# A change to a kernel

A Trainium2 kernel in Tile. Each change is traced through the code before it is run; then its result is given, and at the end why.

## The inputs

From the reference program:

~~~python
D_MODEL = 1024
BATCH = 1
SEQ = 256
DEPTH = 2
N_HEADS = 8
N_KV_HEADS = 2
HEAD_DIM = 64
Q_PER_KV = N_HEADS // N_KV_HEADS
ATTN_WIDTH = N_HEADS * HEAD_DIM
KV_WIDTH = N_KV_HEADS * HEAD_DIM
N_BRANCH = 3
CMP_LEN = 32
CMP_STRIDE = 16
CMP_HIDDEN = 128
SEL_LEN = 64
SEL_TOPK = 16
N_LOCAL_SEL = 2
WINDOW = 512
Q_BLOCK = 64
CONV_WIDTH = D_MODEL // 2
CONV_KERNEL = 31
MIX_WIDTH = ATTN_WIDTH + CONV_WIDTH
IN_WIDTH = ATTN_WIDTH + 6 * KV_WIDTH + N_HEADS * N_BRANCH + 2 * CONV_WIDTH
ROPE_THETA = 500000.0
ROPE_DIM = HEAD_DIM // 4
D_FF = 7 * D_MODEL // 2
N_EXPERTS = 8
TOP_K = 2
MOE_BLOCK = 128
EPS = 1e-6
GRID_W = 64
CTX_LEN = 256
N_MIXERS = 4
ROPE_THETA_2 = 10000.0
NEG_INF = -1e30
Q_BLOCK_2 = 128
D_FF_2 = -(-(8 * D_MODEL) // (3 * 256)) * 256
SWA_HEADS = D_MODEL // HEAD_DIM
SWA_KV_HEADS = 4
SWA_WINDOW = 128
NA_HEADS = D_MODEL // HEAD_DIM
NA_KH = 8
NA_KW = 16
NA_QCB = 16
NA_SLAB = 2 * NA_KW
POOL_WINDOWS = (2, 4, 8, 16)
POOL_GROUPS = len(POOL_WINDOWS)
def setup_inputs(seed=0):
    out = dict(first_inputs(seed))
    for name, value in second_inputs(seed + 1).items():
        if name != "x":
            out[name + "_2"] = value
    return out
def setup_inputs(seed=0):
    import zlib
    import numpy as np
    out = dict(_drawn_inputs(seed))
    spreads = {}
    factors = {'q_norm_g': 5.591,
     'k_norm_g': 4.055,
     'cmp_pos_k': 7.355,
     'conv_ln_b': 3.106,
     'b_ada_2': 6.117,
     'g_mix_2': 8.0,
     'g_ffn_2': 3.683,
     'swa_g_q_2': 8.0,
     'swa_g_k_2': 8.0,
     'swa_sink_2': 8.0,
     'na_g_q_2': 8.0,
     'na_g_k_2': 8.0,
     'na_rpb_2': 8.0}
    for name, (base, spread) in spreads.items():
        noise = np.random.default_rng([zlib.crc32(name.encode()), seed]).standard_normal(out[name].shape)
        drawn = base * np.exp(spread * noise) if base else spread * noise
        out[name] = jnp.asarray(drawn.astype(out[name].dtype))
    for name, factor in factors.items():
        out[name] = (out[name] * factor).astype(out[name].dtype)
    return out
~~~

## The kernel

This version passes the check below. Parts that the changes do not touch are left out, as marked.

~~~python
from contextlib import ExitStack
import math
import numpy as np
import concourse.bass as bass
import concourse.tile as tile
from concourse import mybir
F32 = mybir.dt.float32
F32R = mybir.dt.float32r
BF16 = mybir.dt.bfloat16
I32 = mybir.dt.int32
AF = mybir.ActivationFunctionType
OP = mybir.AluOpType
AX = mybir.AxisListType
PSUM = bass.MemoryType.PSUM
D = 1024
S = 256
HD = 64
EPS = 1e-6
# ... lines 19 to 23 left out
def _const_array():
    parts = []
    pos = 0
    def add(name, a):
        nonlocal pos
        a = np.asarray(a, np.float32).reshape(128, -1)
        CONST_COLS[name] = (pos, pos + a.shape[1])
        pos += a.shape[1]
# ... lines 32 to 47 left out
    kc = np.arange(64)
    add("namask", np.where((kc[None] >= cs[:, None]) & (kc[None] < cs[:, None] + 16), 0.0, NEG))
    add("d32", (np.arange(32)[None, :] == (p % 32)[:, None]).astype(np.float32))
    add("flip", (p[None, :] == (p // 64 * 64 + 63 - p % 64)[:, None]).astype(np.float32))
    f = (np.float32(10000.0) ** (-np.arange(16, dtype=np.float32) / np.float32(16))).astype(np.float32)
    rp = np.zeros((128, 2, 2, 2, 16), np.float32)
    for t in range(2):
        tok = t * 128 + p
        for a, ps in enumerate((tok // 64, tok % 64)):
            ang = (ps.astype(np.float32)[:, None] * f[None, :]).astype(np.float32)
            rp[:, t, 0, a] = np.cos(ang)
            rp[:, t, 1, a] = np.sin(ang)
    add("rope2", rp)
    iv = (np.float32(500000.0) ** (np.float32(-2.0) * np.arange(8, dtype=np.float32) / np.float32(16))).astype(np.float32)
    add("invf", np.broadcast_to(iv[None], (128, 8)))
    e = np.arange(8)
    add("before", np.broadcast_to((e[None, :] < e[:, None]).astype(np.float32).reshape(1, 64), (128, 64)))
    add("isscale", ((p % 48 // 8 == 1) | (p % 48 // 8 == 4)).astype(np.float32))
    add("above", np.where(p[None, :] > p[:, None], NEG, 0.0))
    add("below", np.where(p[None, :] < p[:, None], NEG, 0.0))
    add("tri", (p[:, None] < p[None, :]).astype(np.float32))
    return np.concatenate(parts, axis=1)
CONSTS = _const_array()
def bc(ap, shape):
    return ap.to_broadcast(shape)
class Net:
    def __init__(self, tc, ctx, a, out):
        self.tc = tc
        self.nc = tc.nc
        self.a = a
        self.out = out
        self.ctx = ctx
        P = lambda name, **kw: ctx.enter_context(tc.tile_pool(name=name, **kw))
        self.const = P("const", bufs=1)
        self.wp = P("weights", bufs=1)
        self.xp = P("resid", bufs=1)
        self.ps = P("psum", bufs=1, space=PSUM)
        self.small = P("small", bufs=3)
        self.dram = P("scratch", bufs=1, space=bass.MemoryType.DRAM)
    def acc(self, name="acc"):
        return self.ps.tile([128, 512], F32, tag="acc", bufs=4, name=name)
    def mm(self, name="mm", dt=F32):
        return self.ps.tile([128, 512], dt, tag="mm", bufs=4, name=name)
    def slab(self, src, nk, n, name="w"):
        nc = self.nc
        res = []
        for k0 in range(0, nk, 4):
            raw = self.wp.tile([128, 4, 512], F32, tag="raw", bufs=self.nraw, name=name + "_raw")
            kk = min(4, nk - k0)
            nc.sync.dma_start(raw[:, :kk, :n], src[k0 * 128:(k0 + kk) * 128, :].rearrange("(k p) n -> p k n", p=128))
            for i in range(0, kk, 2):
                hi = self.wp.tile([128, 2, 512], F32R, tag="whi", bufs=self.nhi, name=name + "_hi")
                lo = self.wp.tile([128, 2, 512], F32R, tag="wlo", bufs=self.nhi, name=name + "_lo")
                nc.scalar.activation(hi[:, :, :n], raw[:, i:i + 2, :n], AF.Copy)
                nc.vector.tensor_tensor(lo[:, :, :n], raw[:, i:i + 2, :n], hi[:, :, :n].bitcast(F32), op=OP.subtract)
                for k in range(2):
                    res.append((hi[:, k, :n], lo[:, k, :n]))
        return res
    def slab256(self, src, name="w"):
        nc = self.nc
        raw = self.wp.tile([128, 4, 512], F32, tag="raw", bufs=self.nraw, name=name + "_raw")
        r = raw.rearrange("p a (b n) -> p (a b) n", b=2)
        nc.sync.dma_start(r, src.rearrange("(k p) n -> p k n", p=128))
        res = []
        for i in range(2):
            hl = [self.wp.tile([128, 2, 512], F32R, tag=tag, bufs=self.nhi, name=name + tag) for tag in ("whi", "wlo")]
            self.split(hl[0], hl[1], raw[:, 2 * i:2 * i + 2])
            hi, lo = (y.rearrange("p a (b n) -> p (a b) n", b=2) for y in hl)
            res += [(hi[:, k], lo[:, k]) for k in range(4)]
        return res
    def mm3(self, out, lh, ll, rh, rl, start, stop, **kw):
        mm = self.nc.tensor.matmul
        mm(out, lh, rh, start=start, stop=False, **kw)
        mm(out, lh, rl, start=False, stop=False, **kw)
        mm(out, ll, rh, start=False, stop=stop, **kw)
    def split(self, hi, lo, src):
        self.nc.scalar.activation(hi, src, AF.Copy)
        self.nc.vector.tensor_tensor(lo, src, hi.bitcast(F32), op=OP.subtract)
    def setup(self):
        nc, a, const = self.nc, self.a, self.const
# ... lines 128 to 134 stand in the diff
        self.identr = const.tile([128, 128], F32R, name="identr")
        nc.vector.tensor_copy(self.identr, self.ident)
        self.flipr = const.tile([128, 128], F32R, name="flipr")
        nc.vector.tensor_copy(self.flipr, c["flip"])
        self.identb = const.tile([128, 128], BF16, name="identb")
        nc.vector.tensor_copy(self.identb, self.ident)
        self.x = self.xp.tile([128, 2, D], F32, name="x")
# ... lines 142 to 147 stand in the diff
        tmp = z[:, 0:384]
        nc.sync.dma_start(tmp, a["consts"][:, cw:])
        for i, nm in enumerate(("above", "below", "tri")):
            t = const.tile([128, 128], BF16, name=nm + "b")
            nc.vector.tensor_copy(t, tmp[:, i * 128:(i + 1) * 128])
            setattr(self, nm + "b", t)
        self.onesb = const.tile([128, 128], BF16, name="onesb")
        nc.vector.memset(self.onesb, 1.0)
        self.mean512 = const.tile([128, 128], F32, name="mean512")
        nc.vector.memset(self.mean512, 1.0 / 512)
        rows = z[:, 384:512]
        nc.vector.memset(rows, 0.0)
        r = 0
        self.col = {}
        self.col_at = {}
        self.cols = const.tile([128, 128], F32, name="cols")
        def add(key, src, n):
            nonlocal r
            nc.sync.dma_start(rows[r:r + n, :], src)
            self.col[key] = self.cols[:, r:r + n]
            self.col_at[key] = r
            r += n
        for l in range(2):
            for nm in ("conv_b", "conv_ln_g", "conv_ln_b"):
                add((nm, l), a[nm][l].rearrange("(k p) -> k p", p=128), 4)
        add("c", a["c_2"].rearrange("o (k p) -> (o k) p", p=128), 8)
        add("cc", a["c_ctx_2"].rearrange("(k p) -> k p", p=128), 8)
        for l in range(2):
            for nm in ("cmp_pos_k", "cmp_pos_v"):
                n = 16
                for h in range(2):
                    nc.sync.dma_start(rows[r:r + n, h * 64:(h + 1) * 64], a[nm][l][h * 16:(h + 1) * 16, :])
                self.col[(nm, l)] = self.cols[:, r:r + n]
                r += n
        add(("attn_norm_g", 1), a["attn_norm_g"][1].rearrange("(k p) -> k p", p=128), 8)
        add(("ffn_norm_g", 0), a["ffn_norm_g"][0].rearrange("(k p) -> k p", p=128), 8)
        assert r <= 128
        pt = self.mm()
        nc.tensor.transpose(pt[:, :128], rows, self.ident)
        nc.vector.tensor_copy(self.cols, pt[:, :128])
        cwr = z[:62, 512:1024]
        nc.sync.dma_start(cwr, a["conv_w"].rearrange("l k c -> (l k) c"))
        taps = z[:, 0:256].rearrange("p (l j k) -> p l j k", l=2, j=4)
        nc.gpsimd.memset(taps[:, :, :, 31:], 0.0)
        for j in range(4):
            pt = self.mm()
            nc.tensor.transpose(pt[:, :62], cwr[:, j * 128:(j + 1) * 128], self.ident[:62, :62])
            nc.vector.tensor_scalar(taps[:, :, j, :31], pt[:, :62].rearrange("p (l k) -> p l k", l=2), 0.5, None, op0=OP.mult)
        self.wcol = const.tile([128, 2, 4, 4, 8], F32, name="wcol")
        for q in range(4):
            for r in range(4):
                nc.vector.tensor_copy(self.wcol[32 * r:32 * r + 32, :, :, q, :].rearrange("p l j g -> p (l j) g"),
                                      taps[32 * q:32 * q + 32, :, :, r::4].rearrange("p l j g -> p (l j) g"))
        self.cin = self.dram.tile([2, 4, 128, 288], F32, name="cin")
        self.rope_tables(z[:, 1024:])
        self.ada_setup()
    def rope_tables(self, z):
        nc, a, const = self.nc, self.a, self.const
        pi = const.tile([128, 3], I32, name="pos_i")
        nc.vector.memset(pi, 0)
        pos = a["positions"]
        nc.sync.dma_start(pi[:, 0:2], pos.rearrange("o (t p) -> p (o t)", p=128))
        for h in range(2):
            nc.sync.dma_start(pi[15 * h:15 * h + 15, 2:3],
                                bass.AP(tensor=pos.tensor, offset=pos.offset + 31, ap=[[16, 15], [1, 1]]))
        pf = const.tile([128, 3], F32, name="pos_f")
        nc.vector.tensor_copy(pf, pi)
        z = z[:, :120].rearrange("p (i a f) -> p i a f", i=5, a=3)
        ang = z[:, 4]
        nc.vector.tensor_tensor(ang, bc(pf[:, :, None], [128, 3, 8]), bc(self.c["invf"][:, None, :], [128, 3, 8]),
                                op=OP.mult)
        self.rope1 = const.tile([128, 2, 3, 8], F32, name="rope1")
        two_pi = 2 * math.pi
        c1 = 6.28125
        c2 = float(np.float32(np.round((two_pi - c1) * 2 ** 21) / 2 ** 21))
        c3 = two_pi - c1 - c2
        magic = 1.5 * 2 ** 23
        for i, shift in ((0, 0.25), (1, 0.0)):
            n, r = z[:, 2 * i], z[:, 2 * i + 1]
            nc.vector.tensor_scalar(n, ang, 1 / two_pi, shift, op0=OP.mult, op1=OP.add)
            nc.vector.tensor_scalar(n, n, magic, None, op0=OP.add)
            nc.vector.tensor_scalar(n, n, magic, None, op0=OP.subtract)
            nc.vector.scalar_tensor_tensor(r, n, -c1, ang, op0=OP.mult, op1=OP.add)
            nc.vector.scalar_tensor_tensor(r, n, -c2, r, op0=OP.mult, op1=OP.add)
            nc.vector.scalar_tensor_tensor(r, n, -c3, r, op0=OP.mult, op1=OP.add)
            if i == 0:
                nc.vector.tensor_scalar(r, r, math.pi / 2, None, op0=OP.add)
# ... lines 235 to 245 stand in the diff
        e.tensor_tensor(t, r, r, op=OP.mult)
        e.tensor_tensor(t, t, v, op=OP.mult)
        if e is self.nc.vector:
            e.scalar_tensor_tensor(u, t, -10.0 / 3.0, t, op0=OP.add, op1=OP.mult)
            e.scalar_tensor_tensor(r, u, 5.0, r, op0=OP.add, op1=OP.mult)
            e.scalar_tensor_tensor(t, r, -27.0 / 1024.0, r, op0=OP.mult, op1=OP.mult)
            e.tensor_tensor(t, t, v, op=OP.mult)
            e.scalar_tensor_tensor(r, t, 0.5625, r, op0=OP.add, op1=OP.mult)
        else:
            e.tensor_scalar(u, t, 0.375, -1.25, op0=OP.mult, op1=OP.add)
            e.tensor_tensor(u, u, t, op=OP.mult)
            e.tensor_scalar(u, u, 1.875, None, op0=OP.add)
            e.tensor_tensor(r, r, u, op=OP.mult)
            e.tensor_tensor(t, r, r, op=OP.mult)
            e.tensor_tensor(t, t, v, op=OP.mult)
            e.tensor_scalar(t, t, -0.5, 1.5, op0=OP.mult, op1=OP.add)
            e.tensor_tensor(r, t, r, op=OP.mult)
    def row_rstd(self, x, pool):
        nc = self.nc
# ... lines 265 to 271 stand in the diff
            pool = pool or es.enter_context(self.tc.tile_pool(name="norm", bufs=1))
            for h, t0, a, b in srcs:
                xs = [pool.tile([128, D], F32, tag=tag, bufs=bufs, name="xs") for _ in range(2)]
# ... lines 275 to 281 stand in the diff
                    for i in range(2):
                        for t in range(2):
                            o = 256 * i + 128 * t
                            nc.tensor.transpose(pt[:, o:o + 128], xs[t][:, (k + i) * 128:(k + i + 1) * 128], self.ident)
                    dst = [z[:, k:k + 2, t0 * 128:t0 * 128 + 256] for z in (xh, xl)]
                    p2 = pt.rearrange("p (i t) -> p i t", i=2)
                    if b is None:
                        for i in range(2):
                            nc.scalar.activation(dst[0][:, i], p2[:, i], AF.Copy, scale=a[:, k + i:k + i + 1])
                            nc.vector.scalar_tensor_tensor(dst[1][:, i], p2[:, i], a[:, k + i:k + i + 1],
                                                           dst[0][:, i].bitcast(F32), op0=OP.mult, op1=OP.subtract)
                        continue
                    v = pool.tile([128, 2, 256], F32, tag="v", bufs=2, name="v")
                    for i in range(2):
                        if k % 4 == 0:
                            nc.scalar.activation(v[:, i], p2[:, i], AF.Identity, scale=a[:, k + i:k + i + 1],
                                                 bias=b[:, k + i:k + i + 1])
                        else:
                            nc.vector.tensor_scalar(v[:, i], p2[:, i], a[:, k + i:k + i + 1], b[:, k + i:k + i + 1],
                                                    op0=OP.mult, op1=OP.add)
                    self.split(dst[0], dst[1], v)
    def mcol(self, i, who, part):
        o = 48 * who + 8 * part
        return self.mcols[:, i, o:o + 8]
    def to_T(self, hi, lo, src, t, T=None):
        nc = self.nc
        for h in range(2):
            pt = self.mm("xt")
            for k in range(4):
                nc.tensor.transpose(pt[:, k * 128:(k + 1) * 128], src[:, (4 * h + k) * 128:(4 * h + k + 1) * 128],
                                    self.ident)
            v = pt.rearrange("p (k t) -> p k t", k=4)
            self.split(hi[:, 4 * h:4 * h + 4, t * 128:(t + 1) * 128], lo[:, 4 * h:4 * h + 4, t * 128:(t + 1) * 128], v)
    def brow(self, pool, src, n, tag, bufs=1, eng=None):
        t = pool.tile([128, n], F32, tag=tag, bufs=bufs, name=tag)
        (eng or self.nc.gpsimd).dma_start(t, bass.AP(tensor=src.tensor, offset=src.offset, ap=[[0, 128], [1, n]]))
        return t
    def head_rms(self, pool, v, gains, tag="hsq", bufs=1, eng="PP"):
        nc = self.nc
        H = v.shape[1]
        sq = pool.tile([128, H, HD], F32, tag=tag, bufs=bufs, name="hsq")
# ... lines 323 to 329 stand in the diff
            e[1].tensor_tensor(v[:, h0:h1], v[:, h0:h1], bc(g[:, None, :], [128, h1 - h0, HD]), op=OP.mult)
    def sigmoid_(self, out, x):
        nc = self.nc
        nc.scalar.activation(out, x, AF.Tanh, scale=0.5)
        nc.vector.tensor_scalar(out, out, 0.5, 0.5, op0=OP.mult, op1=OP.add)
    def mixer1(self, l):
        nc, a, tc = self.nc, self.a, self.tc
        P = 128
        x = self.x
        with ExitStack() as es:
            pool = es.enter_context(tc.tile_pool(name=f"mix{l}", bufs=1))
            if l == 0:
                g_row = self.brow(pool, a["attn_norm_g"][l], D, "s4", 3, nc.sync)
            xh = pool.tile([P, 8, S], F32R, tag="xh", name="xh")
            xl = pool.tile([P, 8, S], F32R, tag="xl", name="xl")
            w_in = a["w_in"][l]
            if l:
                self.norm_T(xh, xl, [(x, 0, self.col[("attn_norm_g", 1)], None)], pool, "s4", 3)
            for t in range(2 - 2 * l):
                r = self.row_rstd(x[:, t], pool)
                xs = pool.tile([P, D], F32, tag="s4", bufs=3, name="xs")
                nc.vector.scalar_tensor_tensor(xs, x[:, t], r, g_row, op0=OP.mult, op1=OP.mult)
                self.to_T(xh, xl, xs, t)
            mc = []
            pr = pool.tile([P, 2, 12, HD], F32, tag="pr", name="pr")
            cv = pool.tile([P, 2, 4, HD], F32, name="cv")
            v = pool.tile([P, 2, 2, 2, HD], F32, name="v")
            gt = pool.tile([P, 2, 24], F32, name="gates")
            w0 = self.slab(w_in[:, 512:1024], 8, 512, "wkv")
            for t, pt in enumerate(self.proj_tok(w0, xh, xl, range(2), 512)):
                nc.scalar.activation(cv[:, t].rearrange("p h d -> p (h d)"), pt[:, :256], AF.Copy)
                nc.vector.tensor_copy(pr[:, t, 8:10].rearrange("p h d -> p (h d)"), pt[:, 256:384])
                nc.vector.tensor_copy(v[:, t, 0].rearrange("p h d -> p (h d)"), pt[:, 384:512])
            if l == 0:
                self.setup2(pool.tile([P, 1152], F32, tag="rep2", bufs=1, name="setup"))
            qg = self.brow(pool, a["q_norm_g"][l], HD, "qg")
            kg = self.brow(pool, a["k_norm_g"][l].rearrange("b d -> (b d)"), 3 * HD, "kg")
            w0 = self.slab(w_in[:, 1024:1304], 8, 280, "wkw")
            for t, pt in enumerate(self.proj_tok(w0, xh, xl, range(2), 280)):
                nc.vector.tensor_copy(pr[:, t, 10:12].rearrange("p h d -> p (h d)"), pt[:, :128])
                nc.vector.tensor_copy(v[:, t, 1].rearrange("p h d -> p (h d)"), pt[:, 128:256])
                self.sigmoid_(gt[:, t], pt[:, 256:280])
            w0 = self.slab(w_in[:, 0:512], 8, 512, "wq")
            for t, pt in enumerate(self.proj_tok(w0, xh, xl, range(2), 512)):
                nc.scalar.activation(pr[:, t, 0:8].rearrange("p h d -> p (h d)"), pt, AF.Copy)
            fill = self.conv(l, pool, xh, xl, mc)
            def steps(i):
                for _ in range(self.pre[i]):
                    next(fill, None)
            kcT, vb = self.compress(l, pool, cv, kg)
            steps(0)
            qT = pool.tile([P, 8, S], F32R, name="qT")
            kT = pool.tile([P, 2, 2, 2, S], F32R, name="kT")
            for t in range(2):
                self.head_rms(pool, pr[:, t], [(0, 8, qg), (8, 10, kg[:, 64:128]), (10, 12, kg[:, 128:192])], "s4", 3)
                self.rope16(pool, pr[:, t], self.rope1[:, 0, t], self.rope1[:, 1, t], P)
                hl = pool.tile([P, 8, 2, HD], F32R, tag="s4", bufs=3, name="hl")
                self.split(hl[:, :, 0], hl[:, :, 1], pr[:, t, 0:8])
                for g in range(2):
                    pt = self.mm("qt", F32R)
                    for h in range(4):
                        nc.tensor.transpose(pt[:, h * P:(h + 1) * P], hl[:, 4 * g + h].rearrange("p a d -> p (a d)"),
                                            self.identr)
                    nc.scalar.activation(qT[:, 4 * g:4 * g + 4, t * P:(t + 1) * P],
                                         pt.bitcast(F32).rearrange("p (h t) -> p h t", h=4), AF.Copy)
                kl = pool.tile([P, 4, 2, 2, HD], F32R, tag="s4", bufs=3, name="kl")
                kk = pr[:, t, 8:12]
                self.split(kl[:, :, 0, 0], kl[:, :, 1, 0], kk)
                nc.gpsimd.tensor_copy(kl[:, :, :, 1], kl[:, :, :, 0].bitcast(F32))
                for br in range(2):
                    pt = self.mm("kt", F32R)
                    for i in range(4):
                        nc.tensor.transpose(pt[:, i * P:(i + 1) * P],
                                            kl[:, 2 * br + i // 2, i % 2].rearrange("p a d -> p (a d)"), self.identr)
                    nc.vector.tensor_copy(kT[:, :, :, br, t * P:(t + 1) * P],
                                          pt.bitcast(F32).rearrange("p (a b t) -> p a b t", a=2, b=2))
            yield 1
            steps(1)
            mah, mal = (pool.tile([P, 4, S], F32R, name="ma" + i) for i in "hl")
            pc = self.compressed(pool, qT, kcT, gt)
# ... lines 410 to 434 left out
    def compressed(self, pool, qT, kcT, gt):
# ... lines 436 to 439 left out
        for t in range(2):
# ... lines 441 to 450 left out
            mx = self.small.tile([P, 8], F32, tag="cmx", name="cmx")
# ... lines 452 to 455 left out
            sm = self.small.tile([P, 8], F32, tag="csm", name="csm")
# ... lines 457 to 473 left out
    def rope16(self, pool, v, cos, sin, np_):
        nc = self.nc
        H = v.shape[1]
        t1 = pool.tile([128, H, 8], F32, tag="ra", bufs=1, name="ra")[:np_]
        t2 = pool.tile([128, H, 8], F32, tag="rb", bufs=1, name="rb")[:np_]
        cb = bc(cos[:np_, None, :], [np_, H, 8])
        sb = bc(sin[:np_, None, :], [np_, H, 8])
# ... lines 481 to 487 left out
    def attn1_head(self, pool, h, kv, qT, kT, gt):
        nc = self.nc
        P = 128
        mx = self.small.tile([P, 2, 2], F32, tag="amx", name="amx")
        sm = self.small.tile([P, 2, 2], F32, tag="asm", name="asm")
# ... lines 493 to 527 left out
    def compress(self, l, pool, cv, kg):
        nc, a = self.nc, self.a
        P = 128
        R = pool.tile([P, 2, 16, 32], F32, name="cmpr")
        for t in range(2):
            pt = self.mm("cvt")
            for i in range(4):
                nc.tensor.transpose(pt[:HD, i * P:(i + 1) * P], cv[:, t, i], self.ident)
            src = pt[:HD].rearrange("p (a h n l) -> p a l h n", a=2, h=2, l=16)
            for i in range(2):
                dst = R[0:HD, i, :, :30].rearrange("p l (h n) -> p l h n", h=2)
                m = 8 if t == 0 else 7
                nc.vector.tensor_copy(dst[:, :, :, 8 * t:8 * t + m], src[:, i, :, :, :m])
                dst = R[HD:P, i, :, :30].rearrange("p l (h n) -> p l h n", h=2)
                if t == 0:
                    nc.vector.tensor_copy(dst[:, :, :, 0:7], src[:, i, :, :, 1:8])
                else:
                    nc.vector.tensor_copy(dst[:, :, :, 7:15], src[:, i, :, :, 0:8])
        nc.gpsimd.memset(R[:, :, :, 31:], 0.0)
        ph = self.mm("hid")
        for i, nm in enumerate(("k", "v")):
            nc.vector.tensor_copy(R[:, i, :, 30:31], self.col[("cmp_pos_" + nm, l)][:, :, None])
            src = a["cmp_w1_" + nm][l].rearrange("(u k d) h -> u d k h", u=2, d=HD)
            for k0 in (0, 8):
                w1 = pool.tile([P, 8, P], F32, tag="cw1", bufs=3, name="cw1")
                for u in range(2):
                    nc.sync.dma_start(w1[u * HD:(u + 1) * HD], src[u][:, k0:k0 + 8])
                for k in range(8):
                    q = 32 * (k % 4)
                    nc.tensor.matmul(ph[q:q + 32, i * P:(i + 1) * P], R[:, i, k0 + k, :], w1[:, k, :], start=k0 + k < 4,
                                     stop=k0 + k >= 12, tile_position=(0, q))
        part = pool.tile([P, 256], F32, tag="sg", bufs=1, name="hidp")
        nc.vector.tensor_copy(part, ph[:, :256])
        ph = self.mm("hid2")
        for i in range(2):
            nc.tensor.matmul(ph[:, i * 32:(i + 1) * 32], part[:, i * P:(i + 1) * P], self.c["d32"], start=True, stop=True)
        w2 = pool.tile([P, 3, HD], F32, name="cw2")
        for i, nm in enumerate("kvv"):
            nc.sync.dma_start(w2[:, i], a["cmp_w2_" + nm][l])
        hv = ph[:, :64].rearrange("p (i n) -> p i n", i=2)
        pos = self.small.tile([P, 2], F32, tag="cpos", name="cpos")
        nc.vector.tensor_copy(pos, hv[:, :, 30])
        hx = pool.tile([P, 2, 30], F32, name="cmphx")
        nc.vector.tensor_tensor(hx, hv[:, :, :30], bc(pos[:, :, None], [P, 2, 30]), op=OP.add)
        t1 = pool.tile([P, 2, 30], F32, name="cmpt1")
        nc.vector.tensor_tensor(t1, hx, hx, op=OP.mult)
        nc.vector.tensor_scalar(t1, t1, 0.044715, 1.0, op0=OP.mult, op1=OP.add)
        nc.vector.tensor_tensor(t1, t1, hx, op=OP.mult)
        nc.scalar.activation(t1, t1, AF.Tanh, scale=math.sqrt(2.0 / math.pi))
        nc.vector.tensor_scalar(t1, t1, 0.5, 0.5, op0=OP.mult, op1=OP.add)
        nc.vector.tensor_tensor(hx, hx, t1, op=OP.mult)
        pk = self.mm("kc")
        nc.tensor.matmul(pk[:30, :HD], hx[:, 0], w2[:, 0], start=True, stop=True)
        kc = pool.tile([P, 1, HD], F32, name="kc")
        nc.vector.tensor_copy(kc[:30, 0], pk[:30, :HD])
        self.head_rms30(pool, kc, kg[:, 0:64])
        self.rope16(pool, kc[:30], self.rope1[:, 0, 2], self.rope1[:, 1, 2], 30)
        kl = pool.tile([P, 2, 2, HD], F32R, name="kcl")
        self.split(kl[:30, 0, 0], kl[:30, 1, 0], kc[:30, 0])
        nc.vector.tensor_copy(kl[:30, :, 1], kl[:30, :, 0].bitcast(F32))
        pt = self.mm("kct", F32R)
        for i in range(2):
            nc.tensor.transpose(pt[:, i * 32:i * 32 + 30], kl[:30, i].rearrange("p a d -> p (a d)"), self.identr[:30, :30])
        kcT = pool.tile([P, 2, 2, 16], F32R, name="kcT")
        nc.gpsimd.memset(kcT.bitcast(F32), 0.0)
        nc.vector.tensor_copy(kcT[:, :, :, :15], pt[:, :64].bitcast(F32).rearrange("p (i n) -> p i n", i=2)[:, :, :30]
                              .rearrange("p i (h n) -> p i h n", h=2))
        gr = pool.tile([P, 4, 2, 16], F32, name="gvr")
        nc.vector.memset(gr[:, :, :, 15:], 0.0)
        for kv in range(2):
            nc.vector.tensor_copy(gr[:, 2 * kv:2 * kv + 2, :, :15].rearrange("p c j n -> p (c j) n"),
                                  bc(hx[:, 1, None, kv * 15:(kv + 1) * 15], [P, 4, 15]))
        pv = self.mm("vc")
        nc.tensor.matmul(pv[:, :P], gr.rearrange("p c j n -> p (c j n)"), w2[:, 1:3].rearrange("p j d -> p (j d)"), start=True,
                         stop=True)
        vf = pool.tile([P, P], F32, name="vcf")
        nc.vector.tensor_tensor(vf, pv[:, :P], self.c["blockdiag"], op=OP.mult)
        return kcT, vf
    def head_rms30(self, pool, kc, g):
        nc = self.nc
# ... lines 608 to 614 stand in the diff
        P = 128
        rep = pool.tile([P, 4, 288], F32, tag=f"rep{1 + j % 2}", bufs=1, name="rep")
        d = self.cin[l, j]
        nc.gpsimd.dma_start(bass.AP(tensor=d.tensor, offset=d.offset, ap=[[288, 4], [4 * 288, 32], [1, 288]]), hp[:, j])
        nc.gpsimd.dma_start(rep.rearrange("p q x -> p (q x)")[:, :1148],
                            bass.AP(tensor=d.tensor, offset=d.offset, ap=[[1, 4], [4 * 288, 32], [1, 1148]]))
        ws = pool.tile([P, 32, 32], F32, tag="s4", bufs=3, name="ws")
        nc.vector.tensor_tensor(ws, bc(self.wcol[:, l, j].rearrange("p q g -> p (q g)")[:, :, None], [P, 32, 32]),
                                bc(self.c["d32"][:, None, :], [P, 32, 32]), op=OP.mult)
        pt = self.mm("cv")
        for g in range(8):
            for q in range(4):
                nc.tensor.matmul(pt[32 * q:32 * q + 32, :S], ws[:, 8 * q + g, :], rep[:, q, 4 * g:4 * g + S],
                                 start=g == 0, stop=g == 7, tile_position=(0, 32 * q))
        nc.scalar.activation(y[:, j], pt[:, :S], AF.Identity, bias=self.col[("conv_b", l)][:, j:j + 1])
    def conv(self, l, pool, xh, xl, parts):
        nc = self.nc
        P = 128
        w_in = self.a["w_in"][l]
        hp = pool.tile([P, 4, 288], F32, name="hpad")
        nc.gpsimd.memset(hp[:, :, :30], 0.0)
        nc.gpsimd.memset(hp[:, :, 286:], 0.0)
        y = pool.tile([P, 4, S], F32, tag="pr", name="cy")
        for j in range(4):
            if j % 2 == 0:
                wa, wg = (self.slab256(w_in[:, o + 128 * j:o + 128 * j + 256], "wu") for o in (1304, 1816))
            pt = self.acc("glu")
            for o, w in ((0, wa), (256, wg)):
                for k in range(8):
                    js = slice(j % 2 * P, j % 2 * P + P)
                    self.mm3w(pt[:, o:o + S], w[k][0][:, js], w[k][1][:, js], xh[:, k, :], xl[:, k, :], k == 0, k == 7)
            sg = pool.tile([P, S], F32, tag="sg", bufs=1, name="sg")
            nc.scalar.activation(sg, pt[:, 256:512], AF.Tanh, scale=0.5)
            nc.vector.scalar_tensor_tensor(hp[:, j, 30:286], sg, 1.0, pt[:, 0:256], op0=OP.add, op1=OP.mult)
            yield
            if j:
                self.conv_taps(l, pool, hp, y, j - 1)
                yield
        self.conv_taps(l, pool, hp, y, 3)
        yield
        pm = self.mm("cmean")
        for j in range(4):
            nc.tensor.matmul(pm[:, :S], self.mean512, y[:, j], start=j == 0, stop=j == 3)
        nc.vector.tensor_tensor(y, y, bc(pm[:, None, :S], [P, 4, S]), op=OP.subtract)
        sq = pool.tile([P, 4, S], F32, tag="s4", bufs=3, name="csq")
        nc.scalar.activation(sq, y, AF.Square)
        pv = self.mm("cvar")
        for j in range(4):
            nc.tensor.matmul(pv[:, :S], self.mean512, sq[:, j], start=j == 0, stop=j == 3)
        rs = pool.tile([P, 4, S], F32, tag="s4", bufs=3, name="crs")
        nc.vector.tensor_scalar(rs[:, 1], pv[:, :S], EPS, None, op0=OP.add)
        self.rsqrt(rs[:, 0], rs[:, 1], rs[:, 2], rs[:, 3], nc.vector)
        rs = rs[:, 0]
        nc.vector.tensor_tensor(y, y, bc(rs[:, None, :], [P, 4, S]), op=OP.mult)
        for j in range(4):
            nc.vector.tensor_scalar(y[:, j], y[:, j], self.col[("conv_ln_g", l)][:, j:j + 1],
                                    self.col[("conv_ln_b", l)][:, j:j + 1], op0=OP.mult, op1=OP.add)
        nc.scalar.activation(sq, y, AF.Tanh, scale=0.5)
        nc.vector.tensor_scalar(sq, sq, 0.5, 0.5, op0=OP.mult, op1=OP.add)
        nc.vector.tensor_tensor(y, y, sq, op=OP.mult)
        mh, ml = (pool.tile([P, 4, S], F32R, tag=tag, name="mc" + tag) for tag in ("xh", "xl"))
        self.split(mh, ml, y)
        parts.append((mh, ml))
    def ffn_in(self, xh, xl, wg, wu, T, hh, hl, pool):
        nc = self.nc
        P = 128
        nj = wg[0][0].shape[-1] // P
        si = []
        for w in (wg, wu):
            per = 512 // T
            bk = [b[:, i * T:(i + 1) * T] for b in [self.mm("gu") for _ in range(0, nj, per)] for i in range(per)]
            for k in range(8):
                for j in range(nj):
                    js = slice(j * P, (j + 1) * P)
                    self.mm3w(bk[j], w[k][0][:, js], w[k][1][:, js], xh[:, k, :T], xl[:, k, :T], k == 0 and j % per == 0,
                              k == 7, skip_group_check=True)
            for j in range(nj):
                if w is wg:
                    si.append(pool.tile([P, T], F32, tag="silu", bufs=4, name="silu"))
                    nc.scalar.activation(si[j], bk[j], AF.Silu)
# ... lines 695 to 735 left out
    def moe(self):
# ... lines 737 to 740 left out
        with tc.tile_pool(name="moe", bufs=1) as pool:
            g_row = self.brow(pool, a["ffn_norm_g"][1], D, "s4", 3)
            th = pool.tile([P, 2, D], F32R, name="th")
            tl = pool.tile([P, 2, D], F32R, name="tl")
# ... lines 745 to 749 left out
            with tc.tile_pool(name="route", bufs=1) as rp:
                xh = rp.tile([P, 8, S], F32R, name="xh")
                xl = rp.tile([P, 8, S], F32R, name="xl")
                for t in range(2):
                    r = self.row_rstd(x[:, t], pool)
                    xs = pool.tile([P, D], F32, tag="s4", bufs=3, name="xs")
# ... lines 756 to 769 left out
    def overflow(self, th, tl, pos, gate, cnt):
# ... lines 771 to 776 left out
        with tc.If(most > P):
            with tc.tile_pool(name="over", bufs=1) as pool:
                no = pool.tile([P, 1], F32, name="no")
                nc.vector.memset(no, -1.0)
                with tc.For_i(0, NE, 1) as e:
# ... lines 782 to 810 left out
                    full = slice(0, D)
# ... lines 812 to 870 left out
        nc.vector.tensor_tensor(m64(eq), m64(eq), bc(self.c["before"][:, None, :], [P, 2, 64]), op=OP.mult)
# ... lines 872 to 898 left out
    def one_hot(self, oh, ohT, pos, e0):
        nc = self.nc
        P = 128
        n = pos.shape[2]
# ... lines 903 to 912 left out
    def experts(self, pool, th, tl, oh, ohT, gate):
# ... lines 914 to 955 left out
        def combine(e):
            yh = pool.tile([P, D], F32R, tag="yh", bufs=1, name="yh")
            yl = pool.tile([P, D], F32R, tag="yl", bufs=1, name="yl")
# ... lines 959 to 990 left out
    def ada_setup(self):
        nc, const = self.nc, self.const
        self.cond = const.tile([128, 8, 32], F32, name="cond")
        nc.gpsimd.memset(self.cond, 0.0)
        sg = const.tile([128, 16], F32, name="condsg")
# ... lines 996 to 1001 left out
        self.mod = self.dram.tile([2, 2, 6 * D], F32, name="mod")
        self.mcols = const.tile([128, 2, 96], F32, name="mcols")
        self.mparts = self.dram.tile([2, 4, 2, 6 * D], F32, name="mparts")
# ... lines 1005 to 1044 left out
    def mod_row(self, pool, i, who, part, tag, bufs):
        return self.brow(pool, self.mod[i, who, part * D:(part + 1) * D], D, tag, bufs)
# ... lines 1047 to 1053 left out
    def parts(self, pool, y, i):
        h, l = (pool.tile(y.shape, F32R, name=f"part{i}{c}") for c in "hl")
        for k in range(y.shape[1]):
            self.split(h[:, k], l[:, k], y[:, k])
        return h, l
    def proj_tok2(self, w, m, tiles, n):
        f = [(h[:, k], l[:, k]) for h, l in m for k in range(h.shape[1])]
# ... lines 1061 to 1127 left out
    def swa(self, hc):
# ... lines 1129 to 1131 left out
        with ExitStack() as es:
# ... lines 1133 to 1136 left out
            gq = self.brow(pool, a["swa_g_q_2"][0], HD, "gq")
            gk = self.brow(pool, a["swa_g_k_2"][0], HD, "gk")
# ... lines 1139 to 1142 left out
            kk = pool.tile([P, 4, 4, HD], F32, name="kk")
            v = pool.tile([P, 4, 4, HD], F32, name="v")
            self.all(self.proj256(self.slab256(wq[:, 1024:1280], "wk"), xh, xl, 4, kk))
            self.head_rms(pool, kk.rearrange("p t h d -> p (t h) d"), [(0, 16, gk)], eng="VV")
# ... lines 1147 to 1152 left out
            def queries():
                for g in range(4):
                    qr = main.tile([P, 4, 4, HD], F32, tag="qr", bufs=2, name="qr")
                    yield from self.proj256(self.slab256(wq[:, g * 256:(g + 1) * 256], "wq"), xh, xl, 4, qr)
                    self.head_rms(main, qr.rearrange("p t h d -> p (t h) d"), [(0, 16, gq)], eng="VP" if g else "VV")
# ... lines 1158 to 1170 left out
            def keys(g):
                kT = pool.tile([P, 2, 512], F32R, tag="kT", bufs=2, name="kT")
                kl = pool.tile([P, 4, 2, 2, HD], F32R, tag="kq", bufs=1, name="kl")
                self.split(kl[:, :, 0], kl[:, :, 1], bc(kk[:, :, g, None, :], [P, 4, 2, HD]))
# ... lines 1175 to 1180 left out
            def pair(g, c, kT, qr):
                ql = pool.tile([P, 4, 2, 2, HD], F32R, tag="kq", bufs=1, name="ql")
# ... lines 1183 to 1219 left out
    def swa_probs(self, pool, hg, ctx, q, kT, sink, nsink):
        nc = self.nc
        P = 128
        mx, sm, es = (self.small.tile([P, 2], F32, tag=f"a{i}", name=i) for i in ("mx", "sm", "es"))
# ... lines 1224 to 1250 left out
    def na(self, hc):
# ... lines 1252 to 1254 left out
        with ExitStack() as es:
# ... lines 1256 to 1259 left out
            gq = self.brow(pool, a["na_g_q_2"][0], HD, "gq")
            gk = self.brow(pool, a["na_g_k_2"][0], HD, "gk")
# ... lines 1262 to 1268 left out
            def projections():
                for g in range(4):
                    kr, qr, vr = (main.tile([P, n, 4, HD], F32, tag=nm, bufs=2, name=nm)
                                  for nm, n in (("kr", 4), ("qr", 2), ("vr", 4)))
                    for z, y, gain in ((1, kr, gk), (0, qr, gq)):
                        n = y.shape[1]
                        w = self.slab256(wq[:, z * 1024 + g * 256:z * 1024 + (g + 1) * 256], "wqk")
                        yield from self.proj256(w, xh, xl, n, y)
                        self.head_rms(main, y.rearrange("p t h d -> p (t h) d"), [(0, 4 * n, gain)], eng="VP" if g else "VV")
# ... lines 1278 to 1290 left out
            def pair(g, c, qr, kr, vr):
# ... lines 1292 to 1300 left out
                ql = pool.tile([P, 2, 2, 3, HD], F32R, tag="ql", bufs=1, name="ql")
# ... lines 1302 to 1304 left out
                for t in range(2):
                    pt = self.mm("qt", F32R)
                    for h in range(2):
                        f = ql[:, t, h].rearrange("p a d -> p (a d)")
                        for i in range(2):
                            nc.tensor.transpose(pt[:, (2 * h + i) * P:(2 * h + i + 1) * P], f[:, i * 64:i * 64 + 128],
                                                self.flipr)
                    nc.scalar.copy(qT[:, :, :, t * P:(t + 1) * P], pt.bitcast(F32).rearrange("p (h i t) -> p h i t", h=2, i=2))
                kT = pool.tile([P, 2, 512], F32R, tag="kT", bufs=2, name="kT")
                kl = pool.tile([P, 4, 2, 2, HD], F32R, tag="kl", bufs=1, name="kl")
# ... lines 1315 to 1322 left out
                def pv(p):
                    po = self.mm("po")[:, :256]
                    self.heads_pv(pool, po, lambda k, h: vr[:, k, 2 * c + h],
                                  [lambda t, k, y=y: y[t][:, P * k:P * k + P] for y in p], 4, self.c["flip"], True, True)
# ... lines 1327 to 1339 left out
    def na_probs(self, pool, q, kT, nb):
        nc = self.nc
        P = 128
        mx, sm = (self.small.tile([P, 2], F32, tag=f"a{i}", name=i) for i in ("mx", "sm"))
# ... lines 1344 to 1359 left out
    def ffn2(self, i, hc):
# ... lines 1361 to 1365 left out
        with ExitStack() as es:
# ... lines 1367 to 1373 left out
            y = pool.tile([P, nt, D], F32, name="y")
# ... lines 1375 to 1417 left out
    def run(self, stage=99, first=1):
# ... lines 1419 to 1424 left out
        for st in range(first, 9):
            if st > stage:
                break
            self.eng = nc.gpsimd if st in self.POOL else nc.vector
# ... lines 1429 to 1437 left out
            elif st == 5:
# ... lines 1439 to 1441 left out
                self.hc = self.ctx.enter_context(self.tc.tile_pool(name="ctxp", bufs=1)).tile([128, 2, D], F32, name="hc")
# ... lines 1443 to 1462 left out
def kernel(**inputs):
# ... lines 1464 to 1467 left out
    for name in _INS + ["consts"]:
        v = np.ascontiguousarray(CONSTS if name == "consts" else inputs[name])
        arrays[f"in_{name}_dram"] = v
        args[name] = nc.dram_tensor(f"in_{name}_dram", v.shape, mybir.dt.from_np(v.dtype), kind="ExternalInput").ap()
    out = nc.dram_tensor("out_0_dram", (1, S, D), F32, kind="ExternalOutput").ap()
# ... lines 1473 to 1476 left out
~~~

## The check

Each version is built for the chip and then run in the instruction-level simulator with its race detector on. The run must end, and the outputs must be finite and agree with the reference within bounds. A version can fail by a data race, a semaphore race, a deadlock, NaN or inf, wrong values, a read of memory that it has not written, or a refusal by the build. The simulator fills memory that was never written with NaN and refuses most reads of bytes that still belong to an earlier tile. Tile gives a tile its slot at its first write; tiles of one tag take their slots in the order in which the code first writes them, while other ready work may be reordered; a deadlock over slots is found when the kernel is built.

## Change 1, to the kernel above

~~~diff
--- before.py
+++ after.py
@@ -128,7 +128,6 @@
         cw = CONST_COLS["above"][0]
         self.cst = const.tile([128, cw], F32, name="cst")
         nc.sync.dma_start(self.cst[:, :128], a["consts"][:, :128])
-        nc.sync.dma_start(self.cst[:, 128:], a["consts"][:, 128:cw])
         c = {k: self.cst[:, v[0]:v[1]] for k, v in CONST_COLS.items() if v[0] < cw}
         self.c = c
         self.ident = c["ident"]
@@ -142,6 +141,7 @@
         xv = a["x"][0].rearrange("(t p) d -> p t d", p=128)
         for t in range(2):
             nc.sync.dma_start(self.x[:, t], xv[:, t])
+        nc.sync.dma_start(self.cst[:, 128:], a["consts"][:, 128:cw])
     def setup2(self, z):
         nc, a, const = self.nc, self.a, self.const
         cw = CONST_COLS["above"][0]
@@ -235,11 +235,11 @@
             lim = 3.14159
             nc.vector.tensor_scalar(r, r, lim, -lim, op0=OP.min, op1=OP.max)
             nc.scalar.activation(self.rope1[:, i], r, AF.Sin)
-    def rstd_of(self, ss, shape, n, name="rstd"):
+    def rstd_of(self, ss, shape, n, eng, name="rstd"):
         r = self.small.tile(shape, F32, tag=f"rstd{shape[-1]}", name=name)
         v = self.small.tile(shape, F32, tag=f"var{shape[-1]}", name="var")
-        self.eng.tensor_scalar(v, ss, 1.0 / n, EPS, op0=OP.mult, op1=OP.add)
-        self.rsqrt(r, v, *(self.small.tile(shape, F32, tag=f"rs{i}{shape[-1]}", name="rst") for i in "tu"), self.eng)
+        eng.tensor_scalar(v, ss, 1.0 / n, EPS, op0=OP.mult, op1=OP.add)
+        self.rsqrt(r, v, *(self.small.tile(shape, F32, tag=f"rs{i}{shape[-1]}", name="rst") for i in "tu"), eng)
         return r
     def rsqrt(self, r, v, t, u, e):
         e.tensor_scalar(r.bitcast(I32), v.bitcast(I32), -0.5, float(0x5F3759DF), op0=OP.mult, op1=OP.add)
@@ -265,7 +265,7 @@
         sq = pool.tile([128, D], F32, tag="s4", bufs=3, name="sqj")
         ss = self.small.tile([128, 1], F32, name="ss")
         nc.scalar.activation(sq, x, AF.Square, accum_out=ss)
-        return self.rstd_of(ss, [128, 1], D)
+        return self.rstd_of(ss, [128, 1], D, nc.vector)
     def norm_T(self, xh, xl, srcs, pool=None, tag="xs", bufs=4):
         nc = self.nc
         with ExitStack() as es:
@@ -275,7 +275,7 @@
                 for t in range(2):
                     ss = self.small.tile([128, 1], F32, tag="ss", name="ss")
                     nc.scalar.activation(xs[t], h[:, t], AF.Square, accum_out=ss)
-                    r = self.rstd_of(ss, [128, 1], D)
+                    r = self.rstd_of(ss, [128, 1], D, nc.vector)
                     nc.vector.tensor_scalar(xs[t], h[:, t], r, None, op0=OP.mult)
                 for k in range(0, 8, 2):
                     pt = self.mm("xt")
@@ -323,7 +323,7 @@
         nc.scalar.activation(sq, v, AF.Square)
         ss = self.small.tile([128, H], F32, tag=f"hss{H}", name="hss")
         nc.vector.tensor_reduce(ss, sq, axis=AX.X, op=OP.add)
-        r = self.rstd_of(ss, [128, H], HD)
+        r = self.rstd_of(ss, [128, H], HD, self.eng)
         e = [nc.vector if c == "V" else nc.gpsimd for c in eng]
         e[0].tensor_tensor(v, v, bc(r[:, :, None], [128, H, HD]), op=OP.mult)
         for h0, h1, g in gains:
@@ -608,7 +608,7 @@
         sq = pool.tile([128, HD], F32, name="sq30")
         ss = self.small.tile([128, 1], F32, tag="ss30", name="ss30")
         nc.scalar.activation(sq[:30], kc[:30, 0], AF.Square, accum_out=ss[:30])
-        r = self.rstd_of(ss[:30], [30, 1], HD)
+        r = self.rstd_of(ss[:30], [30, 1], HD, self.eng)
         nc.vector.scalar_tensor_tensor(kc[:30, 0], kc[:30, 0], r, g[:30], op0=OP.mult, op1=OP.mult)
     def conv_taps(self, l, pool, hp, y, j):
         nc = self.nc
~~~

### Trace

1. The hunks, in order.
 - setup, first hunk: removes `nc.sync.dma_start(self.cst[:, 128:], a["consts"][:, 128:cw])`, which stood just after the load of columns 0 to 127 of `cst` (pool `const`, bufs 1).
 - setup, second hunk: puts the same DMA after the two loads of `self.x`.
 - `rstd_of`: gains a positional `eng`; its `tensor_scalar` and `self.rsqrt` use it in place of `self.eng`. Tags `rstd{n}`, `var{n}`, `rst{n}{n}`-style scratch in `small` keep shape and order.
 - `row_rstd` and `norm_T`: pass `nc.vector`, shape [128, 1].
 - `head_rms` and `head_rms30`: pass `self.eng`, shapes [128, H] and [30, 1].

2. Column positions in `cst`. `add` in `_const_array` sets `CONST_COLS[name] = (pos, pos + a.shape[1])` with `pos` only growing. Before "flip" come at least `namask`, whose free size is 64 (from `kc = np.arange(64)`), and `d32`, whose free size is 32. So flip starts at column 96 or later, and being `p[None, :] == ...` reshaped to 128 rows it is 128 wide. Its range therefore ends at 224 or later. The lines 32 to 47 are left out, but they can only push it further right. Whatever `ident` takes, flip cannot lie wholly inside columns 0 to 127.

3. Upper end of the range. "flip" is added before "above", and `cw = CONST_COLS["above"][0]`, so flip satisfies `v[0] < cw` and `c["flip"]` is a slice of `self.cst`. Its bytes past column 127 are written by exactly one printed instruction: the moved DMA. The other load of `cst`, `self.cst[:, :128]`, stops at 127.

4. Order of code in setup after the change:
 - `nc.sync.dma_start(self.cst[:, :128], ...)`
 - `c = {...}`, `self.ident = c["ident"]`
 - `nc.vector.tensor_copy(self.identr, self.ident)`
 - `nc.vector.tensor_copy(self.flipr, c["flip"])`
 - `nc.vector.tensor_copy(self.identb, self.ident)`
 - `self.x = ...`, two DMAs into `self.x`
 - `nc.sync.dma_start(self.cst[:, 128:], a["consts"][:, 128:cw])`

 Question: does anything make the copy into `flipr` wait for the moved DMA? Tile draws dependencies from the accesses in the order in which the code makes them. When the copy is traced, the only earlier write to `cst` is of columns 0 to 127. The later DMA meets an earlier read of the same bytes, so the edge drawn is a write after read: the DMA waits for the copy. The order is thus fixed the wrong way round. No reordering of ready work can put the DMA first.

5. Could those bytes hold something useful at that time? `cst` is a tile of the bufs 1 pool `const`, the first one written there in the printed lines, and it has its slot from its first write, the load of columns 0 to 127. Nothing printed writes columns 128 upward before the copy. The bytes were never written, and the simulator has filled them with NaN. The VectorE copy reads all 128 columns of flip, of which at least 96 are at or beyond column 128. This is a read of unwritten memory, on every schedule.

6. Does the bad value stay harmless? `self.flipr` has no second printed write. `na` uses it as the identity-like operand in `nc.tensor.transpose(pt[...], f[:, i * 64:i * 64 + 128], self.flipr)`. By the Trainium skill's page on TensorE, a transpose is a matmul against that operand, so `qT` and the scores depend on it. The fault is live, not dead code; but the read in setup comes much earlier.

7. Is `ident` safe? `self.ident` feeds `identr`, `identb` and later transposes. The separate first load of 128 columns fits it if "ident" is added first; the line is among those left out. The finding of steps 4 and 5 does not need it.

8. Among the slices of `cst` read later, `c["invf"]`, `c["d32"]`, `c["blockdiag"]`, `c["before"]` and the `flip` operand of `heads_pv` are read from `rope_tables`, `compress` and later methods, all traced after setup. Those reads follow the moved DMA in the code, so an ordinary read after write orders them. Only the `flipr` copy is caught.

9. `rstd_of` signature. The printed callers are `row_rstd`, `norm_T`, `head_rms` and `head_rms30`, and each now passes four positional arguments with an engine fourth. Callers in left-out lines, if there are any, are not visible. The printed ones bind correctly: `eng` is an engine object with `tensor_scalar`.

10. `self.rsqrt` on VectorE for the [128, 1] case. The VectorE branch uses t = r·r·v, u = (t − 10/3)·t, r = (u + 5)·r, which is 8/3 of the other branch's r·(0.375t² − 1.25t + 1.875). The last step then needs 1.5·3/8 = 0.5625 and 0.5·(3/8)³ = 27/1024, and the code has exactly these. Both branches give the same function up to rounding. The `e is self.nc.vector` test holds for `nc.vector`, since `nc = self.nc`. Operands are SBUF tiles, legal on either engine. Values hold.

11. Pool `small` rotation with bufs 3: the tags and the order of first writes (v, then r, t, u) do not change with the engine. In stages where `self.eng` is GpSimd, the result `r` in `norm_T` is now made on VectorE, and its consumer `nc.vector.tensor_scalar(xs[t], ...)` is ordered by Tile's edges. No new cycle or unsynchronised access arises.

12. Weighing. The engine hunks are sound as far as printed. The moved DMA leaves `nc.vector.tensor_copy(self.flipr, c["flip"])` reading columns of `cst` before their sole writer, with Tile's own edge forcing that order, so it is no race. It is met in setup, before any stage. The forecast is a failure by reading memory never written; its NaN filling, carried into the transposes of `na`, would be the secondary way for it to show.

Verdict before the run: it reads memory that it has not written, or goes out of bounds (chance of passing: 3 in 100).

### Result

The version read memory that it had not written, or went out of bounds.

~~~text
RuntimeError: Attempt to read data for sbuf tensor cst_72 (id: 6) accessed memory that's uninitialized
~~~

## Trying a fix

Steps 4 and 5 found it: the uninitialized bytes of `cst_72` are columns of `c["flip"]` from 128 on. The repair must put the `flipr` copy behind their load; moving the copy, not the DMA, keeps `self.x` loading first. No other printed reader precedes that load.

~~~diff
--- before.py
+++ after.py
@@ -134,6 +134,4 @@
         self.identr = const.tile([128, 128], F32R, name="identr")
         nc.vector.tensor_copy(self.identr, self.ident)
-        self.flipr = const.tile([128, 128], F32R, name="flipr")
-        nc.vector.tensor_copy(self.flipr, c["flip"])
         self.identb = const.tile([128, 128], BF16, name="identb")
         nc.vector.tensor_copy(self.identb, self.ident)
@@ -143,4 +141,6 @@
             nc.sync.dma_start(self.x[:, t], xv[:, t])
         nc.sync.dma_start(self.cst[:, 128:], a["consts"][:, 128:cw])
+        self.flipr = const.tile([128, 128], F32R, name="flipr")
+        nc.vector.tensor_copy(self.flipr, c["flip"])
     def setup2(self, z):
         nc, a, const = self.nc, self.a, self.const
~~~

The copy into `flipr` now follows both loads of `cst`, so Tile draws a read after write and the copy waits. `flipr` keeps its size and its own tag in `const`, so the space total does not change. The remaining risks are a left-out caller of `rstd_of` that lacks the new argument, and `ident` not lying in columns 0 to 127, which the split load makes unlikely. A pass is expected. Chance of passing: 93 in 100.

The patched version passed the check.

The run confirms the order fault and the patch; the patched version was not run on a chip. The patch cures: the copy now reads loaded columns, and the late wide load and engine hunks stay. The pair could also open `setup2`, with `self.c["flip"]`, if no left-out line reads `flipr` earlier; that placement was not run. No run tested the `rstd_of` hunks alone.

## Why change 1 failed

The deciding rule is Tile's: dependencies follow the accesses in code order, so a read written ahead of the load makes the load wait for it. Before the change, the wide load stood before the copy and gave a read after write. On a chip (not run) `flipr` would take whatever bytes SBUF held, and `na` uses it as the transposing operand, so the code itself implies wrong values there.

The trace in hindsight. The forecast before the run was right. Steps 2 to 5 decided it, and they hold. Step 1 misnames the scratch tags, which `tag=f"rs{i}{shape[-1]}"` makes `rst{n}` and `rsu{n}`. That `ident` fits in the first 128 columns (step 7) rested on a left-out line; the pass of the patched version, which keeps `identr` and `identb` ahead of the wide load, supports it. Step 9's unseen callers are likewise eased by that pass. The trace named no second independent fault; the NaN in `na` was a consequence of the first.

To carry over. When a load of part of a tile is moved later, work out the column range of each named slice and check that every reader that needs the loaded columns still comes after the load in the code, because Tile orders by that sequence.
